# A change to a kernel

A Trainium2 kernel in Tile. Each change is traced through the code before it is run; then its result is given, and at the end why.

## The inputs

From the reference program:

~~~python
D_MODEL = 1024
BATCH = 1
SEQ = 1024
DEPTH = 1
RET_HEADS = 4
RET_HEAD_DIM = 128
RET_WIDTH = RET_HEADS * RET_HEAD_DIM
RET_CHUNK = 128
ROPE_BASE = 10000.0
SGU_GROUPS = 4
SGU_GROUP_DIM = 128
SGU_WIDTH = SGU_GROUPS * SGU_GROUP_DIM
SGU_CHUNK = 128
MIX_WIDTH = RET_WIDTH + SGU_WIDTH
PROJ_WIDTH = 4 * RET_WIDTH + 2 * SGU_WIDTH
D_FF = 2816
CONV_WIDTH = 3
EPS = 1e-6
kernel_name = "hymba_style_retention_sgu_convffn"
_first_inputs = setup_inputs
_narrow_inputs = setup_inputs
_drawn_inputs = setup_inputs
def setup_inputs(seed: int = 0) -> dict:
    key = jax.random.key(seed)
    ks = jax.random.split(key, 16)
    f32 = jnp.float32
    nrm = lambda k, shape, scale: jax.random.normal(k, shape, f32) * scale
    return {
        "x": nrm(ks[0], (BATCH, SEQ, D_MODEL), 1.0),
        "mix_norm_g": 1.0 + nrm(ks[1], (DEPTH, D_MODEL), 0.01),
        "w_in": nrm(ks[2], (DEPTH, D_MODEL, PROJ_WIDTH), D_MODEL ** -0.5),
        "ret_norm_g": 1.0 + nrm(ks[3], (DEPTH, RET_WIDTH), 0.01),
        "sgu_ln_g": 1.0 + nrm(ks[4], (DEPTH, SGU_GROUPS, SGU_GROUP_DIM), 0.01),
        "sgu_ln_b": nrm(ks[5], (DEPTH, SGU_GROUPS, SGU_GROUP_DIM), 0.01),
        "sgu_w_s": nrm(ks[6], (DEPTH, SGU_GROUPS, SGU_CHUNK, SGU_CHUNK), SGU_CHUNK ** -0.5),
        "sgu_b_s": 1.0 + nrm(ks[7], (DEPTH, SGU_GROUPS, SGU_CHUNK), 0.01),
        "w_out": nrm(ks[8], (DEPTH, MIX_WIDTH, D_MODEL), MIX_WIDTH ** -0.5),
        "ffn_norm_g": 1.0 + nrm(ks[9], (DEPTH, D_MODEL), 0.01),
        "w_up": nrm(ks[10], (DEPTH, D_MODEL, 2 * D_FF), D_MODEL ** -0.5),
        "conv_w": nrm(ks[11], (DEPTH, CONV_WIDTH, 2 * D_FF), CONV_WIDTH ** -0.5),
        "conv_b": nrm(ks[12], (DEPTH, 2 * D_FF), 0.01),
        "w_down": nrm(ks[13], (DEPTH, D_FF, D_MODEL), D_FF ** -0.5),
        "final_norm_g": 1.0 + nrm(ks[14], (D_MODEL,), 0.01),
    }
def setup_inputs(seed=0):
    import zlib
    import numpy as np
    out = dict(_first_inputs(seed))
    spreads = {}
    factors = {'mix_norm_g': 5.241,
     'ret_norm_g': 8.0,
     'sgu_ln_g': 8.0,
     'sgu_ln_b': 8.0,
     'sgu_b_s': 8.0,
     'ffn_norm_g': 8.0,
     'conv_b': 8.0,
     'final_norm_g': 5.738}
    for name, (base, spread) in spreads.items():
        noise = np.random.default_rng([zlib.crc32(name.encode()), seed]).standard_normal(out[name].shape)
        drawn = base * np.exp(spread * noise) if base else spread * noise
        out[name] = __import__('jax').numpy.asarray(drawn.astype(out[name].dtype))
    for name, factor in factors.items():
        out[name] = (out[name] * factor).astype(out[name].dtype)
    return out
def setup_inputs(seed=0):
    out = dict(_narrow_inputs(seed))
    wider = {'ret_norm_g': 8.2,
     'sgu_ln_g': 11.4,
     'sgu_ln_b': 10.43,
     'sgu_b_s': 8.06,
     'ffn_norm_g': 5.55,
     'conv_b': 5.52,
     'final_norm_g': 6.42}
    for name, times in wider.items():
        mean = out[name].mean()
        out[name] = (mean + times * (out[name] - mean)).astype(out[name].dtype)
    return out
def setup_inputs(seed=0):
    import zlib
    import numpy as np
    out = dict(_drawn_inputs(seed))
    spreads = {}
    factors = {}
    for name, (base, spread) in spreads.items():
        noise = np.random.default_rng([zlib.crc32(name.encode()), seed]).standard_normal(out[name].shape)
        drawn = base * np.exp(spread * noise) if base else spread * noise
        out[name] = __import__('jax').numpy.asarray(drawn.astype(out[name].dtype))
    for name, factor in factors.items():
        out[name] = (out[name] * factor).astype(out[name].dtype)
    return out
~~~

## The kernel

This version passes the check below. Lines that stand in the diff are not repeated here, as marked.

~~~python
import math
from contextlib import ExitStack
import numpy as np
import concourse.bass as bass
import concourse.tile as tile
from concourse import mybir
from concourse._compat import with_exitstack
F32 = mybir.dt.float32
F32R = mybir.dt.float32r
AF = mybir.ActivationFunctionType
ALU = mybir.AluOpType
P = 128
D = 1024
S = 1024
KT = D // P
NCH = S // P
NH = 4
NG = 4
FF = 2816
FT = FF // P
# ... lines 21 to 27 stand in the diff
    inv = np.power(10000.0, -np.arange(half) / half).astype(f)
    ang = (np.arange(S, dtype=f)[:, None] * inv[None, :]).astype(f)
    cos, sin = np.cos(ang).astype(f), np.sin(ang).astype(f)
    cosT = np.concatenate([cos.T, cos.T], 0)
    sinT = np.concatenate([sin.T, -sin.T], 0)
    lg = np.log(f(1.0) - np.power(f(2.0), f(-5.0) - np.arange(NH, dtype=f))).astype(f)
    pos = np.arange(P, dtype=f)
    diff = pos[None, :] - pos[:, None]
    scale = f(P ** -0.5)
    dm = np.where(diff[None] >= 0, np.exp(lg[:, None, None] * np.maximum(diff, f(0))[None]), f(0)).astype(f)
    maskT = (dm * scale).transpose(1, 0, 2)
    kdec = (np.exp(lg[:, None] * (f(P) - f(1) - pos)[None]).astype(f) * scale).T
    qdec = np.exp(lg[:, None] * (pos + f(1))[None]).astype(f)
# ... lines 41 to 49 stand in the diff
        "cdec": [float(c) for c in cdec],
    }
HC = host_constants()
VEC = {"g1": (0, 8), "g2": (8, 8), "gf": (16, 8), "gr": (24, 4), "lng": (28, 4), "kdec": (32, 4), "cw": (36, 132), "cb": (168, 44)}
NVEC = 212
@with_exitstack
# ... lines 56 to 84 stand in the diff
        wl = wp.tile([P, 8, P], F32R, tag="wl", name=name + "l")
        nc.scalar.activation(wh[:, :n], src, AF.Copy)
# ... lines 87 to 103 stand in the diff
        n = len(r)
# ... lines 105 to 339 stand in the diff
                nc.scalar.activation(sq, y, AF.Square)
            else:
                t = H(f"xq{th}{n}")
                nc.scalar.activation(t, y, AF.Square)
# ... lines 344 to 422 stand in the diff
        nc.vector.tensor_tensor(a, a, b, ALU.mult)
# ... lines 424 to 437 stand in the diff
                    x2[n] = U(f"x2{n}")
# ... lines 439 to 464 stand in the diff
    a = {k: np.asarray(v) for k, v in inputs.items()}
    c = np.ascontiguousarray
    def cols(w, kt):
        j = w.shape[1] // P
        return c(w.reshape(kt, P, j, P).transpose(1, 2, 0, 3))
    def per_part(v):
        return v.reshape(-1, P).T
    x = a["x"][0]
    vec = np.concatenate([
        per_part(a["mix_norm_g"][0]), per_part(a["ffn_norm_g"][0]), per_part(a["final_norm_g"]),
        per_part(a["ret_norm_g"][0]), per_part(a["sgu_ln_g"][0]), HC["kdec"],
        per_part(a["conv_w"][0]), per_part(a["conv_b"][0])], axis=1)
    arrays = {
        "xT": c(x.T.reshape(KT, P, S).transpose(1, 0, 2)),
        "xN": c(x.reshape(NCH, P, D).transpose(1, 0, 2)),
        "w_in": cols(a["w_in"][0], KT),
        "w_out": cols(a["w_out"][0], KT),
        "w_up": cols(a["w_up"][0], KT),
        "w_down": cols(a["w_down"][0], FT),
        "vec": c(vec),
# ... lines 485 to 491 stand in the diff
    out = nc.dram_tensor("out_0", (P, KT, S), F32, kind="ExternalOutput").ap()
    with tile.TileContext(nc, schedule_with_timeline_sim=True) as tc:
        decoder_layer(tc, io, out)
    r = run_bass_kernel_spmd(nc, [{f"in_{k}": v for k, v in arrays.items()}], core_ids=[0])
    o = r.results[0]["out_0"]
    return c(o.transpose(2, 1, 0).reshape(1, S, D))
~~~

## The check

Each version is built for the chip and then run in the instruction-level simulator with its race detector on. The run must end, and the outputs must be finite and agree with the reference within bounds. A version can fail by a data race, a semaphore race, a deadlock, NaN or inf, wrong values, a read of memory that it has not written, or a refusal by the build. The simulator fills memory that was never written with NaN and refuses most reads of bytes that still belong to an earlier tile. Tile gives a tile its slot at its first write; tiles of one tag take their slots in the order in which the code first writes them, while other ready work may be reordered; a deadlock over slots is found when the kernel is built.

## Change 1, to the kernel above

~~~diff
--- before.py
+++ after.py
@@ -21,7 +21,7 @@
 HALF = 512
 EPS = 1e-6
 PAIR = (P, 2, HALF)
-CHUNKS = [(0, 6), (6, 12), (12, 17), (17, 22)]
+CHUNKS = [(0, 6), (6, 12), (12, 18), (18, 22)]
 def host_constants():
     f = np.float32
     half = P // 2
@@ -41,9 +41,8 @@
     cdec = np.exp(lg * f(P)).astype(f)
     tri = (pos[:, None] <= pos[None, :]).astype(f)
     return {
+        "mq": np.ascontiguousarray(np.stack([maskT, np.broadcast_to(qdec[None], (P, NH, P))], 2).astype(f)),
         "rope": np.ascontiguousarray(np.stack([cosT, sinT], 1).astype(f)),
-        "maskT": np.ascontiguousarray(maskT.astype(f)),
-        "qdec": np.ascontiguousarray(np.broadcast_to(qdec[None], (P, NH, P)).astype(f)),
         "kdec": np.ascontiguousarray(kdec.astype(f)),
         "tri": tri,
         "ident": np.eye(P, dtype=f),
@@ -56,29 +55,34 @@
 def decoder_layer(ctx, tc, io, out):
     nc = tc.nc
     cp = ctx.enter_context(tc.tile_pool(name="cp", bufs=1))
-    up = ctx.enter_context(tc.tile_pool(name="up", bufs=35))
-    hp = ctx.enter_context(tc.tile_pool(name="hp", bufs=5))
-    wp = ctx.enter_context(tc.tile_pool(name="wp", bufs=4))
+    up = ctx.enter_context(tc.tile_pool(name="up", bufs=38))
+    hp = ctx.enter_context(tc.tile_pool(name="hp", bufs=4))
+    wp = ctx.enter_context(tc.tile_pool(name="wp", bufs=3))
     sp = ctx.enter_context(tc.tile_pool(name="sp", bufs=2))
     pp = ctx.enter_context(tc.tile_pool(name="pp", bufs=4, space=bass.MemoryType.PSUM))
     dp = ctx.enter_context(tc.tile_pool(name="dp", bufs=1, space=bass.MemoryType.DRAM))
     def U(name, dt=F32, shape=(P, 1024)):
         return up.tile(list(shape), dt, tag="u", name=name)
-    def H(name, dt=F32, shape=(P, 512)):
-        return hp.tile(list(shape), dt, tag="h", name=name)
+    def H(name, shape=(P, 512)):
+        return hp.tile(list(shape), F32, tag="h", name=name)
     def A(name):
-        return pp.tile([P, HALF], F32, tag="acc", name=name)
+        return pp.tile([P, HALF], F32, tag="acc", name=name, bufs=5)
     def M(name, shape=(P, 512)):
-        return pp.tile(list(shape), F32, tag="sm", name=name)
+        return pp.tile(list(shape), F32, tag="sm", name=name, bufs=3)
+    def W(name):
+        return wp.tile([P, 8, P], F32, tag="w", name=name, bufs=4)
     vec = cp.tile([P, NVEC], F32, name="vec")
     ident = cp.tile([P, P], F32, name="ident")
     ones = cp.tile([P, P], F32, name="ones")
+    tri = cp.tile([P, P], F32, name="tri")
     epst = cp.tile([P, 1], F32, name="epst")
     mhalf = cp.tile([P, 8], F32, name="mhalf")
+    rc1 = cp.tile([P, 8], F32, name="rc1")
     def V(key, j=None):
         o, n = VEC[key]
         return vec[:, o:o + n] if j is None else vec[:, o + j:o + j + 1]
     hs = lambda t, h: t[:, h * HALF:(h + 1) * HALF]
+    cut = lambda n: slice(n * P, (n + 1) * P)
     def split_w(src, name):
         n = src.shape[1]
         wh = wp.tile([P, 8, P], F32R, tag="wh", name=name + "h")
@@ -87,17 +91,13 @@
         nc.vector.tensor_tensor(wl[:, :n], src, wh[:, :n].bitcast(F32), ALU.subtract)
         return wh, wl
     def load_w(src, name, n=KT):
-        w = wp.tile([P, 8, P], F32, tag="w", name=name, bufs=5)
+        w = W(name)
         nc.sync.dma_start(w[:, :n], src)
         return split_w(w[:, :n], name)
-    def split(src, name, g=None):
+    def split(src, name):
         h, l = U(name + "h", F32R, src.shape), U(name + "l", F32R, src.shape)
-        if g is None:
-            nc.scalar.activation(h, src, AF.Copy)
-            nc.vector.tensor_tensor(l, src, h.bitcast(F32), ALU.subtract)
-        else:
-            nc.scalar.activation(h, src, AF.Identity, scale=g)
-            nc.vector.scalar_tensor_tensor(l, src, g, h.bitcast(F32), ALU.mult, ALU.subtract)
+        nc.scalar.activation(h, src, AF.Copy)
+        nc.vector.tensor_tensor(l, src, h.bitcast(F32), ALU.subtract)
         return h, l
     def mm(ps, w, r):
         wh, wl = w
@@ -105,235 +105,300 @@
         for k in range(n):
             rh, rl = r[k]
             for t, (a, b) in enumerate(((wh, rh), (wh, rl), (wl, rh))):
-                nc.tensor.matmul(ps, a[:, k], b, start=(k == 0 and t == 0), stop=(k == n - 1 and t == 2))
-    def halves(r, half):
-        return [(hs(h, half), hs(l, half)) for h, l in r]
-    def pairs(r):
-        return [(h[:, m], l[:, m]) for h, l in r for m in range(2)]
-    def project(src, r, name, w=None):
-        if w is None:
-            w = load_w(src, name)
+                a = a[k] if isinstance(a, list) else a[:, k]
+                nc.tensor.matmul(ps, a, b, start=(k == 0 and t == 0), stop=(k == n - 1 and t == 2))
+    def product(ps, w, o, r, start):
+        wh, wl = w
+        for k in range(4):
+            rh, rl = r[k // 2]
+            for t, (a, b) in enumerate(((wh, rh), (wh, rl), (wl, rh))):
+                nc.tensor.matmul(ps, a[:, o + k], b[:, k % 2], start=(start and k == 0 and t == 0), stop=(k == 3 and t == 2), skip_group_check=not start)
+    def UW(name):
+        return U(name, F32, (P, 8, P))
+    def steps(ws, R, name, res, tile=W):
+        wa, wb = ws
+        sub = lambda o, a, b, op=ALU.subtract: nc.vector.tensor_tensor(o, a, b, op)
+        La = split_w(wa, name + "a")
+        yield
+        X, Z = A(name + "X"), A(name + "Z")
+        ra, rb = U(name + "ra"), U(name + "rb")
+        res += [ra, rb]
+        p1 = H(name + "p1")
+        product(X, La, 0, R["R11"], True)
+        nc.scalar.activation(p1, X, AF.Copy)
+        product(Z, La, 4, R["R21"], True)
+        sub(hs(ra, 0), Z, p1, ALU.add)
+        yield
+        s12 = tile(name + "s")
+        sub(s12[:, :4], wb[:, :4], wb[:, 4:], ALU.add)
+        sub(s12[:, 4:], s12[:, :4], wa[:, :4])
+        Ls = split_w(s12, name + "b")
+        yield
+        Y = A(name + "Y")
+        p5, u2 = H(name + "p5"), H(name + "u2")
+        product(Y, Ls, 0, R["T1"], True)
+        nc.scalar.activation(p5, Y, AF.Copy)
+        yield
+        product(X, Ls, 4, R["T2"], False)
+        nc.scalar.activation(u2, X, AF.Copy)
+        yield
+        s34 = tile(name + "t")
+        sub(s34[:, 4:], wa[:, 4:], s12[:, 4:])
+        sub(s34[:, :4], wa[:, :4], wb[:, :4])
+        Lt = split_w(s34, name + "c")
+        yield
+        product(Y, Lt, 4, R["R22"], False)
+        sub(hs(ra, 1), Y, u2, ALU.add)
+        yield
+        product(X, Lt, 0, R["T3"], False)
+        sub(hs(rb, 1), X, p5, ALU.add)
+        yield
+        Lb = split_w(wb[:, 4:], name + "d")
+        yield
+        product(X, Lb, 0, R["T4"], False)
+        nc.scalar.activation(hs(rb, 0), X, AF.Copy)
+        yield
+    def load_pair(srcs, name, tile=W):
+        ws = [tile(f"{name}w{j}") for j in range(2)]
+        for w, src in zip(ws, srcs):
+            nc.sync.dma_start(w, src)
+        return ws
+    def unit(srcs, R, name):
         res = []
-        for half in range(2):
-            ps = A(f"{name}p{half}")
-            mm(ps, w, pairs(r[half]))
-            res.append(ps)
+        for _ in steps(load_pair(srcs, name), R, name, res):
+            pass
         return res
-    wv, wk = [wp.tile([P, 8, P], F32, tag="w", name=f"w{j}0", bufs=5) for j in range(2)]
+    def first_units(blocks, ws, names):
+        r11, r21, r12, r22 = blocks
+        R = {}
+        res = [[], []]
+        g = [steps(w, R, n, r, t) for w, n, r, t in zip(ws, names, res, (W, UW))]
+        def both():
+            for x in g:
+                next(x)
+        def block(key, parts):
+            R[key] = [split(p, f"{key}{j}") for j, p in enumerate(parts)]
+        def sub(eng, o, a, b):
+            for j in range(2):
+                eng.tensor_tensor(o[j], a[j], b[j], ALU.subtract)
+        block("R11", r11)
+        both()
+        block("R21", r21)
+        both()
+        sub(nc.vector, r11, r12, r11)
+        block("T1", r11)
+        sub(nc.gpsimd, r12, r22, r12)
+        both()
+        both()
+        sub(nc.vector, r11, r22, r11)
+        block("T2", r11)
+        both()
+        block("R22", r22)
+        both()
+        both()
+        sub(nc.gpsimd, r21, r21, r11)
+        block("T3", r12)
+        both()
+        block("T4", r21)
+        both()
+        both()
+        return R, res
+    ws0 = [[W("wk0"), W("wq0")], [UW("wv0"), UW("wg0")]]
     raw = [[U(f"x{half}{j}", F32, PAIR) for j in range(4)] for half in range(2)]
     xn = [U(f"xn{n}") for n in range(NCH)]
     rope = [U("cosR"), U("sinR")]
-    mq = U("mq", F32, (P, 2, NH, P))
-    with tc.manual_schedule(engines={mybir.EngineType.SP}):
-        nc.sync.dma_start(vec, io["vec"])
-        nc.sync.dma_start(wv, io["w_in"][:, 8])
-        for half in range(2):
-            for j in range(4):
-                nc.sync.dma_start(raw[half][j], io["xT"][:, 2 * j:2 * j + 2, half * HALF:(half + 1) * HALF])
-            if half == 0:
-                nc.sync.dma_start(wk, io["w_in"][:, 4])
-        for n in range(NCH):
-            nc.sync.dma_start(xn[n], io["xN"][:, n])
-        nc.sync.dma_start(ident, io["ident"])
-        for j in range(2):
-            nc.sync.dma_start(rope[j], io["rope"][:, j])
-        nc.sync.dma_start(mq[:, 0], io["maskT"])
-        nc.sync.dma_start(mq[:, 1], io["qdec"])
-    with tc.manual_schedule(engines={mybir.EngineType.Activation, mybir.EngineType.DVE}):
-        first = [split_w(wv, "wv0")]
-        x = [[], []]
-        for half in range(2):
-            for j in range(4):
-                r = raw[half][j]
-                h, l = U(f"x{half}{j}h", F32R, PAIR), U(f"x{half}{j}l", F32R, PAIR)
-                for m in range(2):
-                    g = V("g1", 2 * j + m)
-                    nc.scalar.activation(h[:, m], r[:, m], AF.Identity, scale=g)
-                    nc.vector.scalar_tensor_tensor(l[:, m], r[:, m], g, h[:, m].bitcast(F32), ALU.mult, ALU.subtract)
-                x[half].append((h, l))
-            if half == 0:
-                first.append(split_w(wk, "wk0"))
     nc.vector.memset(ones, 1.0)
     nc.vector.memset(epst, EPS)
     nc.vector.memset(mhalf, -0.5)
-    def rstd_columns(ss, name):
+    with tc.manual_schedule(engines={mybir.EngineType.SP}):
+        def ldx(half, j):
+            nc.sync.dma_start(raw[half][j], io["xT"][:, 2 * j:2 * j + 2, half * HALF:(half + 1) * HALF])
+        def ldw(u, m, j):
+            nc.sync.dma_start(ws0[u][m], io["w_in"][:, j])
+        nc.sync.dma_start(vec, io["vec"])
+        ldx(0, 0)
+        ldw(0, 0, 4)
+        ldx(0, 1)
+        ldx(0, 2)
+        ldx(0, 3)
+        ldw(1, 0, 8)
+        ldx(1, 0)
+        ldx(1, 1)
+        ldw(0, 1, 0)
+        ldx(1, 2)
+        ldx(1, 3)
+        ldw(1, 1, 12)
+        nc.sync.dma_start(ident, io["ident"])
+        for n in range(NCH):
+            nc.sync.dma_start(xn[n], io["xN"][:, n])
+        for j in range(2):
+            nc.sync.dma_start(rope[j], io["rope"][:, j])
+        nc.sync.dma_start(tri, io["tri"])
+    for half in range(2):
+        for j in range(4):
+            for m in range(2):
+                r = raw[half][j][:, m]
+                if half == 0:
+                    nc.vector.tensor_scalar(r, r, V("g1", 2 * j + m), None, ALU.mult)
+                else:
+                    nc.scalar.activation(r, r, AF.Identity, scale=V("g1", 2 * j + m))
+    R, early = first_units([raw[0][:2], raw[0][2:], raw[1][:2], raw[1][2:]], ws0, ["A0", "B0"])
+    def rstd_columns(ss, width, name):
+        n = ss.shape[1]
         ms = sp.tile([P, 8], F32, tag="ms", name=name + "ms")
-        nc.vector.tensor_scalar(ms, ss, 1.0 / D, EPS, ALU.mult, ALU.add)
+        nc.vector.tensor_scalar(ms[:, :n], ss, 1.0 / width, EPS, ALU.mult, ALU.add)
         rc = sp.tile([P, 8], F32, tag="rc", name=name + "rc")
-        nc.gpsimd.tensor_tensor(rc, ms, mhalf, ALU.pow)
+        nc.gpsimd.tensor_tensor(rc[:, :n], ms[:, :n], mhalf[:, :n], ALU.pow)
         return rc
-    def spread(rc, dst, name):
-        dg = U(name + "dg", F32, (P, 8, P))
-        nc.vector.tensor_tensor(dg, ident.unsqueeze(1).to_broadcast([P, 8, P]), rc.unsqueeze(2).to_broadcast([P, 8, P]), ALU.mult)
-        for half in range(2):
-            ps = M(f"{name}bc{half}")
-            nc.tensor.matmul(ps, ones, dg[:, half * 4:(half + 1) * 4], start=True, stop=True)
-            nc.scalar.activation(hs(dst, half), ps, AF.Copy)
     ss1 = sp.tile([P, 8], F32, tag="ss", name="ss1")
     for n in range(NCH):
         nc.scalar.activation(xn[n], xn[n], AF.Square, accum_out=ss1[:, n:n + 1])
-    rc1 = cp.tile([P, 8], F32, name="rc1")
-    nc.vector.tensor_copy(rc1, rstd_columns(ss1, "r1"))
+    nc.vector.tensor_copy(rc1, rstd_columns(ss1, D, "r1"))
     rb1 = U("rb1")
-    spread(rc1, rb1, "r1")
+    dg = U("dg", F32, (P, 8, P))
+    nc.vector.tensor_tensor(dg, ident.unsqueeze(1).to_broadcast([P, 8, P]), rc1.unsqueeze(2).to_broadcast([P, 8, P]), ALU.mult)
+    for half in range(2):
+        ps = M(f"r1bc{half}")
+        nc.tensor.matmul(ps, ones, dg[:, half * 4:(half + 1) * 4], start=True, stop=True)
+        nc.scalar.activation(hs(rb1, half), ps, AF.Copy)
     for j in range(2):
         nc.vector.tensor_tensor(rope[j], rope[j], rb1, ALU.mult)
     mixd = dp.tile([P, 8, S], F32, name="mixd")
+    chunks = lambda t: t.rearrange("p (n c) -> p n c", c=P)
+    def rotate(t, name):
+        b = U(name + "b")
+        nc.vector.tensor_tensor(b[0:64], t[64:128], rope[1][64:128], ALU.mult)
+        nc.vector.tensor_tensor(b[64:128], t[0:64], rope[1][0:64], ALU.mult)
+        nc.vector.tensor_tensor(t, t, rope[0], ALU.mult)
+        nc.gpsimd.tensor_tensor(t, t, b, ALU.add)
+    def small4(name, f, n=4):
+        ps = M(name, (P, 4, P))
+        for j in range(n):
+            f(ps[:, j], j)
+        return ps
+    def mixed(half):
+        cols = slice(half * HALF, (half + 1) * HALF)
+        rows = [(0, 2), (4, 6), (2, 4), (6, 7)]
+        ld = [U(f"mr{half}{a}", F32, (P, b - a, HALF)) for a, b in rows]
+        for t, (a, b) in zip(ld, rows):
+            nc.sync.dma_start(t, mixd[:, a:b, cols])
+        res = []
+        for t, (a, b) in zip(ld, rows):
+            hi, lo = split(t, f"mx{half}{a}")
+            res += [(hi[:, m], lo[:, m]) for m in range(b - a)]
+        return res
+    MIX = [0, 1, 4, 5, 2, 3, 6, 7]
     for h in range(NH):
-        def rot(ps, name):
-            t = U(name)
-            for half in range(2):
-                a, b = H(f"{name}a{half}"), H(f"{name}b{half}")
-                nc.vector.tensor_tensor(a, ps[half], hs(rope[0], half), ALU.mult)
-                nc.vector.tensor_tensor(b[0:64], ps[half][64:128], hs(rope[1], half)[64:128], ALU.mult)
-                nc.vector.tensor_tensor(b[64:128], ps[half][0:64], hs(rope[1], half)[0:64], ALU.mult)
-                nc.gpsimd.tensor_tensor(hs(t, half), a, b, ALU.add)
-            return t
-        vT = U(f"vT{h}")
-        pv = project(io["w_in"][:, 8 + h], x, f"wv{h}", first[0] if h == 0 else None)
-        for half in range(2):
-            nc.scalar.activation(hs(vT, half), pv[half], AF.Copy)
-        kT = rot(project(io["w_in"][:, 4 + h], x, f"wk{h}", first[1] if h == 0 else None), f"kT{h}")
-        qT = rot(project(io["w_in"][:, h], x, f"wq{h}"), f"qT{h}")
-        v = U(f"v{h}", F32, (P, 8, P))
+        hc = sp.tile([P, 4, P], F32, tag="hc", name=f"hc{h}")
+        nc.sync.dma_start(hc[:, 0:2], io["mq"][:, h])
+        kT, qT = early[0] if h == 0 else unit([io["w_in"][:, 4 + h], io["w_in"][:, h]], R, f"A{h}")
+        rotate(kT, f"k{h}")
+        rotate(qT, f"q{h}")
         kn = U(f"kn{h}", F32, (P, 8, P))
         for half in range(2):
-            pk, pt = M(f"pk{h}{half}", (P, 4, P)), M(f"pvt{h}{half}", (P, 4, P))
-            for j in range(4):
-                n = half * 4 + j
-                nc.tensor.transpose(pk[:, j], kT[:, n * P:(n + 1) * P], ident)
-                nc.tensor.transpose(pt[:, j], vT[:, n * P:(n + 1) * P], ident)
+            pk = small4(f"pk{h}{half}", lambda o, j: nc.tensor.transpose(o, kT[:, cut(half * 4 + j)], ident))
             nc.scalar.activation(kn[:, half * 4:half * 4 + 4], pk, AF.Identity, scale=V("kdec", h))
-            nc.vector.tensor_tensor(v[:, half * 4:half * 4 + 4], pt, rc1[:, half * 4:half * 4 + 4].unsqueeze(2).to_broadcast([P, 4, P]), ALU.mult)
-        qd = U(f"qd{h}", F32, (P, 8, P))
-        nc.gpsimd.tensor_tensor(qd, qT.rearrange("p (n t) -> p n t", t=P), mq[:, 1, h].unsqueeze(1).to_broadcast([P, 8, P]), ALU.mult)
         sT = U(f"sT{h}", F32, (P, 8, P))
         for half in range(2):
-            pS = M(f"pS{h}{half}", (P, 4, P))
+            ps = small4(f"pS{h}{half}", lambda o, j: nc.tensor.matmul(o, kT[:, cut(half * 4 + j)], qT[:, cut(half * 4 + j)], start=True, stop=True))
+            nc.vector.tensor_tensor(sT[:, half * 4:half * 4 + 4], ps, hc[:, 0].unsqueeze(1).to_broadcast([P, 4, P]), ALU.mult)
+        qd = chunks(qT)
+        nc.gpsimd.tensor_tensor(qd, qd, hc[:, 1].unsqueeze(1).to_broadcast([P, 8, P]), ALU.mult)
+        vT, sg = early[1] if h == 0 else unit([io["w_in"][:, 8 + h], io["w_in"][:, 12 + h]], R, f"B{h}")
+        v = chunks(vT)
+        pv = [small4(f"pv{h}{half}", lambda o, j: nc.tensor.transpose(o, vT[:, cut(half * 4 + j)], ident)) for half in range(2)]
+        for half in range(2):
+            nc.vector.tensor_tensor(v[:, half * 4:half * 4 + 4], pv[half], rc1[:, half * 4:half * 4 + 4].unsqueeze(2).to_broadcast([P, 4, P]), ALU.mult)
+        nc.vector.tensor_tensor(sg, sg, rb1, ALU.mult)
+        nc.scalar.activation(sg, sg, AF.Silu)
+        pkv = [small4(f"pkv{h}{half}", lambda o, j: nc.tensor.matmul(o, kn[:, half * 4 + j], v[:, half * 4 + j], start=True, stop=True), 4 - half) for half in range(2)]
+        st = kn
+        for n in range(NCH - 1):
+            src = pkv[n // 4][:, n % 4]
+            if n == 0:
+                nc.vector.tensor_copy(st[:, 0], src)
+            else:
+                nc.vector.scalar_tensor_tensor(st[:, n], st[:, n - 1], HC["cdec"][h], src, ALU.mult, ALU.add)
+        ss = sp.tile([P, 8], F32, tag="ss", name=f"oss{h}")
+        of = U(f"of{h}", F32, (P, 8, P))
+        for half in range(2):
+            lo = half * 4
+            def attend(o, j):
+                n = lo + j
+                nc.tensor.matmul(o, sT[:, n], v[:, n], start=True, stop=(n == 0))
+                if n:
+                    nc.tensor.matmul(o, qd[:, n], st[:, n - 1], start=False, stop=True)
+            po = small4(f"po{h}{half}", attend)
+            on = of[:, lo:lo + 4]
             for j in range(4):
-                n = half * 4 + j
-                nc.tensor.matmul(pS[:, j], kT[:, n * P:(n + 1) * P], qT[:, n * P:(n + 1) * P], start=True, stop=True)
-            nc.vector.tensor_tensor(sT[:, half * 4:half * 4 + 4], pS, mq[:, 0, h].unsqueeze(1).to_broadcast([P, 4, P]), ALU.mult)
-        st = U(f"st{h}", F32, (P, 8, P))
-        for half in range(2):
-            lo, hi = half * 4, min(half * 4 + 4, NCH - 1)
-            pkv = M(f"pkv{h}{half}", (P, 4, P))
-            for n in range(lo, hi):
-                nc.tensor.matmul(pkv[:, n - lo], kn[:, n], v[:, n], start=True, stop=True)
-            for n in range(lo, hi):
-                if n == 0:
-                    nc.vector.tensor_copy(st[:, 1], pkv[:, 0])
-                else:
-                    nc.vector.scalar_tensor_tensor(st[:, n + 1], st[:, n], HC["cdec"][h], pkv[:, n - lo], ALU.mult, ALU.add)
-        pg = project(io["w_in"][:, 12 + h], x, f"wg{h}")
-        sg = U(f"sg{h}")
-        for half in range(2):
-            nc.vector.tensor_tensor(hs(sg, half), pg[half], hs(rb1, half), ALU.mult)
-        nc.scalar.activation(sg, sg, AF.Silu)
-        om = U(f"om{h}")
-        for half in range(2):
-            po = M(f"po{h}{half}", (P, 4, P))
-            for j in range(4):
-                n = half * 4 + j
-                nc.tensor.matmul(po[:, j], v[:, n], sT[:, n], start=True, stop=(n == 0))
-                if n:
-                    nc.tensor.matmul(po[:, j], st[:, n], qd[:, n], start=False, stop=True)
-            pof = po.rearrange("p a b -> p (a b)")
-            o = H(f"o{h}{half}")
-            nc.scalar.activation(o, pof, AF.Copy)
-            sq = H(f"osq{h}{half}")
-            nc.scalar.activation(sq, o, AF.Square)
-            pm = M(f"pm{h}{half}")
-            nc.tensor.matmul(pm, ones, sq, start=True, stop=True)
-            rs = H(f"ors{h}{half}")
-            nc.scalar.activation(rs, pm, AF.Sqrt, scale=1.0 / P, bias=epst)
-            nc.vector.reciprocal(rs, rs)
-            nc.gpsimd.tensor_tensor(o, o, rs, ALU.mult)
-            nc.vector.scalar_tensor_tensor(hs(om, half), o, V("gr", h), hs(sg, half), ALU.mult, ALU.mult)
-        nc.sync.dma_start(mixd[:, h], om)
-    ws = U("ws", F32, (P, 2, NG, P))
-    nc.sync.dma_start(ws[:, 0], io["wsT"])
-    tri = cp.tile([P, P], F32, name="tri")
-    nc.sync.dma_start(tri, io["tri"])
-    nc.vector.tensor_tensor(ws[:, 0], ws[:, 0], tri.unsqueeze(1).to_broadcast([P, NG, P]), ALU.mult)
-    lb = U("lb", F32, (P, 2, NG, P))
-    nc.sync.dma_start(lb[:, 0], io["lnb"].partition_broadcast(P))
-    nc.sync.dma_start(lb[:, 1], io["bs"].partition_broadcast(P))
-    pc = M("pc", (P, NG, P))
-    for g in range(NG):
-        nc.tensor.matmul(pc[:, g], lb[:, 0, g], ws[:, 0, g], start=True, stop=True)
-    nc.vector.tensor_tensor(lb[:, 1], pc, lb[:, 1], ALU.add)
-    for g in range(NG):
-        psv = project(io["w_in"][:, 20 + g], x, f"ws{g}")
-        svT = U(f"svT{g}")
-        for half in range(2):
-            nc.scalar.activation(hs(svT, half), psv[half], AF.Copy)
-        sv = U(f"sv{g}", F32, (P, 8, P))
+                nc.scalar.activation(on[:, j], po[:, j], AF.Square, accum_out=ss[:, lo + j:lo + j + 1])
+            rc = rstd_columns(ss[:, lo:lo + 4], P, f"o{h}{half}")
+            nc.vector.tensor_tensor(on, po, rc[:, :4].unsqueeze(2).to_broadcast([P, 4, P]), ALU.mult)
+            pt = small4(f"pt{h}{half}", lambda o, j: nc.tensor.transpose(o, on[:, j], ident))
+            nc.vector.scalar_tensor_tensor(hs(sg, half), pt.rearrange("p a b -> p (a b)"), V("gr", h), hs(sg, half), ALU.mult, ALU.mult)
+        nc.sync.dma_start(mixd[:, h], sg)
+        g = h
+        ws, cb = hc[:, 2], hc[:, 3]
+        nc.sync.dma_start(ws, io["wsT"][:, g])
+        nc.vector.tensor_tensor(ws, ws, tri, ALU.mult)
+        lb = sp.tile([P, P], F32, tag="lb", name=f"lb{g}", bufs=1)
+        nc.sync.dma_start(lb, io["lnb"][g].partition_broadcast(P))
+        nc.sync.dma_start(cb, io["bs"][g].partition_broadcast(P))
+        pc = M(f"pc{g}", (P, P))
+        nc.tensor.matmul(pc, lb, ws, start=True, stop=True)
+        nc.vector.tensor_tensor(cb, pc, cb, ALU.add)
+        svT, u = unit([io["w_in"][:, 20 + g], io["w_in"][:, 16 + g]], R, f"G{g}")
+        if g == NG - 1:
+            mx = [mixed(0), None]
+        nc.vector.tensor_tensor(u, u, rb1, ALU.mult)
+        nc.scalar.activation(u, u, AF.Gelu)
+        sv = chunks(svT)
+        pt = [small4(f"psv{g}{half}", lambda o, j: nc.tensor.transpose(o, svT[:, cut(half * 4 + j)], ident)) for half in range(2)]
         bst = sp.tile([P, 8, 6], F32, tag="bst", name=f"bst{g}")
         mv = sp.tile([P, 8, 2], F32, tag="mv", name=f"mv{g}")
-        for half in range(2):
-            pt = M(f"psvt{g}{half}", (P, 4, P))
-            for j in range(4):
-                n = half * 4 + j
-                nc.tensor.transpose(pt[:, j], svT[:, n * P:(n + 1) * P], ident)
-            for j in range(4):
-                n = half * 4 + j
-                nc.scalar.activation(sv[:, n], pt[:, j], AF.Gelu, scale=rc1[:, n:n + 1])
+        for n in range(NCH):
+            nc.scalar.activation(sv[:, n], pt[n // 4][:, n % 4], AF.Gelu, scale=rc1[:, n:n + 1])
         for n in range(NCH):
             nc.vector.bn_stats(bst[:, n], sv[:, n])
             nc.vector.bn_aggr(mv[:, n], bst[:, n])
-        ve = sp.tile([P, 8], F32, tag="ve", name=f"ve{g}")
-        nc.vector.tensor_scalar(ve, mv[:, :, 1], EPS, None, ALU.add)
-        rv = sp.tile([P, 8], F32, tag="rv", name=f"rv{g}")
-        nc.gpsimd.tensor_tensor(rv, ve, mhalf, ALU.pow)
+        rv = rstd_columns(mv[:, :, 1], 1.0, f"v{g}")
         for n in range(NCH):
             nc.vector.tensor_scalar(sv[:, n], sv[:, n], mv[:, n, 0:1], rv[:, n:n + 1], ALU.subtract, ALU.mult)
-        m = U(f"m{g}", F32, (P, 8, P))
+        mf = U(f"m{g}", F32, (P, 8, P))
         for half in range(2):
-            pm = M(f"pmx{g}{half}", (P, 4, P))
-            for j in range(4):
-                nc.tensor.matmul(pm[:, j], sv[:, half * 4 + j], ws[:, 0, g], start=True, stop=True)
-            nc.vector.scalar_tensor_tensor(m[:, half * 4:half * 4 + 4], pm, V("lng", g), lb[:, 1, g].unsqueeze(1).to_broadcast([P, 4, P]), ALU.mult, ALU.add)
-        pu = project(io["w_in"][:, 16 + g], x, f"wu{g}")
-        u = U(f"u{g}")
-        for half in range(2):
-            nc.vector.tensor_tensor(hs(u, half), pu[half], hs(rb1, half), ALU.mult)
-        nc.scalar.activation(u, u, AF.Gelu)
-        mf = m.rearrange("p a b -> p (a b)")
-        nc.gpsimd.tensor_tensor(mf, mf, u, ALU.mult)
-        nc.sync.dma_start(mixd[:, 4 + g], mf)
-    mx = [[], []]
-    for half in range(2):
-        mr = [U(f"mr{half}{j}", F32, PAIR) for j in range(4)]
-        for j in range(4):
-            nc.sync.dma_start(mr[j], mixd[:, 2 * j:2 * j + 2, half * HALF:(half + 1) * HALF])
-        for j in range(4):
-            mx[half].append(split(mr[j], f"mx{half}{j}"))
+            m = mf[:, half * 4:half * 4 + 4]
+            pm = small4(f"pmx{g}{half}", lambda o, j: nc.tensor.matmul(o, sv[:, half * 4 + j], ws, start=True, stop=True))
+            nc.vector.scalar_tensor_tensor(m, pm, V("lng", g), cb.unsqueeze(1).to_broadcast([P, 4, P]), ALU.mult, ALU.add)
+            nc.gpsimd.tensor_tensor(hs(u, half), m.rearrange("p a b -> p (a b)"), hs(u, half), ALU.mult)
+        if g < NG - 1:
+            nc.sync.dma_start(mixd[:, 4 + g], u)
     def rstd_rows(sq, name):
-        pm = A(name + "pm")
-        nc.tensor.matmul(pm, ones, sq, start=True, stop=True)
+        n = sq.shape[1]
+        pm = M(name + "pm")
+        nc.tensor.matmul(pm[:, :n], ones, sq, start=True, stop=True)
         rs = H(name)
-        nc.scalar.activation(rs, pm, AF.Sqrt, scale=1.0 / D, bias=epst)
-        nc.vector.reciprocal(rs, rs)
+        nc.scalar.activation(rs[:, :n], pm[:, :n], AF.Sqrt, scale=1.0 / D, bias=epst)
+        nc.vector.reciprocal(rs[:, :n], rs[:, :n])
         return rs
     x2d = dp.tile([P, 8, S], F32, name="x2d")
-    R = {}
-    nrm = [None, None]
-    def split2(parts, name):
-        hl = [split(p, f"{name}{j}") for j, p in enumerate(parts)]
-        R[name] = hl
+    nrm = []
+    m7 = split(u, "mx7")
+    mx[1] = mixed(1)
+    for half in range(2):
+        mx[half].append(tuple(hs(t, half) for t in m7))
     for th in range(2):
         cols = slice(th * HALF, (th + 1) * HALF)
         sq = H(f"sq{th}")
         xr = []
         for n in range(8):
-            w = load_w(io["w_out"][:, n], f"wo{th}{n}")
+            wh, wl = load_w(io["w_out"][:, n], f"wo{th}{n}")
+            w = [[t[:, k] for k in MIX] for t in (wh, wl)]
             if n % 2 == 0:
                 t = U(f"xr{th}{n}", F32, PAIR)
                 nc.sync.dma_start(t, io["xT"][:, n:n + 2, cols])
                 xr.append(t)
             ps = A(f"po{th}{n}")
-            mm(ps, w, pairs(mx[th]))
+            mm(ps, w, mx[th])
             y = xr[-1][:, n % 2]
             nc.vector.tensor_tensor(y, ps, y, ALU.add)
             if n == 0:
@@ -344,79 +409,30 @@
                 nc.vector.tensor_tensor(sq, sq, t, ALU.add)
             if n % 2:
                 nc.sync.dma_start(x2d[:, n - 1:n + 1, cols], xr[-1])
-        rs = rstd_rows(sq, f"r2{th}")
-        nx = []
+        nx = [U(f"nx{th}{j}", F32, PAIR) for j in range(4)]
+        for n in range(8):
+            nc.scalar.activation(nx[n // 2][:, n % 2], xr[n // 2][:, n % 2], AF.Identity, scale=V("g2", n))
+        rs = rstd_rows(sq, f"r2{th}").unsqueeze(1).to_broadcast(list(PAIR))
         for j in range(4):
-            t = U(f"nx{th}{j}", F32, PAIR)
-            for m in range(2):
-                nc.vector.scalar_tensor_tensor(t[:, m], xr[j][:, m], V("g2", 2 * j + m), rs, ALU.mult, ALU.mult)
-            nx.append(t)
-        nrm[th] = nx
-        if th == 0:
-            split2(nx[:2], "R11")
-            split2(nx[2:], "R21")
-    def comb(a, b, name):
-        res = []
-        for j in range(2):
-            t = U(f"{name}{j}", F32, PAIR)
-            nc.vector.tensor_tensor(t, a[j], b[j], ALU.subtract)
-            res.append(t)
-        return res
-    r11, r21, r12, r22 = nrm[0][:2], nrm[0][2:], nrm[1][:2], nrm[1][2:]
-    t1 = comb(r12, r11, "T1")
-    split2(t1, "T1")
-    t2 = comb(r22, t1, "T2")
-    split2(t2, "T2")
-    t3 = comb(r22, r12, "T3")
-    split2(t3, "T3")
-    split2(r22, "R22")
-    t4 = comb(r21, t2, "T4")
-    split2(t4, "T4")
+            (nc.gpsimd if th and j > 1 else nc.vector).tensor_tensor(nx[j], nx[j], rs, ALU.mult)
+        nrm += [nx[:2], nx[2:]]
     gd = dp.tile([P, FT, S], F32, name="gd")
-    def product(ps, w, o, r, start, stop):
-        wh, wl = w
-        for k in range(4):
-            rh, rl = R[r][k // 2]
-            for t, (a, b) in enumerate(((wh, rh), (wh, rl), (wl, rh))):
-                nc.tensor.matmul(ps, a[:, o + k], b[:, k % 2], start=(start and k == 0 and t == 0), stop=(k == 3 and t == 2), skip_group_check=not start)
     def taps(r, i):
         t = U(f"cv{i}")
         nc.scalar.activation(t, r, AF.Identity, scale=V("cw", 88 + i), bias=V("cb", i))
         nc.vector.scalar_tensor_tensor(t[:, 1:], r[:, :S - 1], V("cw", 44 + i), t[:, 1:], ALU.mult, ALU.add)
         nc.vector.scalar_tensor_tensor(t[:, 2:], r[:, :S - 2], V("cw", i), t[:, 2:], ALU.mult, ALU.add)
         return t
+    R, early = first_units(nrm, [load_pair([io["w_up"][:, i], io["w_up"][:, FT + i]], f"u{i}", (W, UW)[i]) for i in range(2)], ["u0", "u1"])
+    def gates(lo, hi):
+        gr = [U(f"gr{i}") for i in range(lo, hi)]
+        for i in range(lo, hi):
+            nc.sync.dma_start(gr[i - lo], gd[:, i])
+        return [split(gr[i - lo], f"g{i}") for i in range(lo, hi)]
     for i in range(FT):
-        wa = wp.tile([P, 8, P], F32, tag="w", name=f"ua{i}", bufs=5)
-        nc.sync.dma_start(wa, io["w_up"][:, i])
-        wb = wp.tile([P, 8, P], F32, tag="w", name=f"ub{i}", bufs=5)
-        nc.sync.dma_start(wb, io["w_up"][:, FT + i])
-        s12 = wp.tile([P, 8, P], F32, tag="w", name=f"us{i}", bufs=5)
-        s34 = wp.tile([P, 8, P], F32, tag="w", name=f"ut{i}", bufs=5)
-        L1 = split_w(wa, f"la{i}")
-        nc.vector.tensor_tensor(s12[:, :4], wb[:, :4], wb[:, 4:], ALU.add)
-        nc.vector.tensor_tensor(s12[:, 4:], s12[:, :4], wa[:, :4], ALU.subtract)
-        L12 = split_w(s12, f"lb{i}")
-        nc.vector.tensor_tensor(s34[:, :4], wa[:, :4], wb[:, :4], ALU.subtract)
-        nc.vector.tensor_tensor(s34[:, 4:], wa[:, 4:], s12[:, 4:], ALU.subtract)
-        L34 = split_w(s34, f"lc{i}")
-        L2 = split_w(wb[:, 4:], f"ld{i}")
-        X, Dp, E = A(f"X{i}"), A(f"D{i}"), M(f"E{i}")
-        ra, rb = U(f"ra{i}"), U(f"rb{i}")
-        p1, p5, u2 = H(f"p1{i}"), H(f"p5{i}"), H(f"u2{i}")
-        product(X, L1, 0, "R11", True, False)
-        nc.scalar.activation(p1, X, AF.Copy)
-        product(Dp, L12, 0, "T1", True, False)
-        nc.scalar.activation(p5, Dp, AF.Copy)
-        product(X, L12, 4, "T2", False, False)
-        nc.scalar.activation(u2, X, AF.Copy)
-        product(E, L1, 4, "R21", True, True)
-        nc.vector.tensor_tensor(hs(ra, 0), E, p1, ALU.add)
-        product(X, L34, 0, "T3", False, False)
-        nc.vector.tensor_tensor(hs(rb, 1), X, p5, ALU.add)
-        product(Dp, L34, 4, "R22", False, True)
-        nc.vector.tensor_tensor(hs(ra, 1), Dp, u2, ALU.add)
-        product(X, L2, 0, "T4", False, True)
-        nc.scalar.activation(hs(rb, 0), X, AF.Copy)
+        ra, rb = early[i] if i < 2 else unit([io["w_up"][:, i], io["w_up"][:, FT + i]], R, f"u{i}")
+        if i == FT - 1:
+            gs0 = gates(*CHUNKS[0])
         a = taps(ra, i)
         nc.scalar.activation(a, a, AF.Silu)
         b = taps(rb, FT + i)
@@ -424,14 +440,9 @@
         nc.sync.dma_start(gd[:, i], a)
     x2 = [None] * 8
     for c, (lo, hi) in enumerate(CHUNKS):
-        gs = []
-        for i in range(lo, hi):
-            gr = U(f"gr{i}")
-            nc.sync.dma_start(gr, gd[:, i])
-            gs.append(split(gr, f"g{i}"))
-        last = c == len(CHUNKS) - 1
         nk = hi - lo
-        if not last:
+        gs = gates(lo, hi) if c else gs0
+        if c < len(CHUNKS) - 1:
             for n in range(8):
                 w = load_w(io["w_down"][:, n, lo:hi], f"wd{c}{n}", nk)
                 if c == 0:
@@ -439,26 +450,41 @@
                     nc.sync.dma_start(x2[n], x2d[:, n])
                 for half in range(2):
                     ps = A(f"pd{c}{n}{half}")
-                    mm(ps, w, halves(gs, half))
+                    mm(ps, w, [(hs(a, half), hs(b, half)) for a, b in gs])
                     nc.vector.tensor_tensor(hs(x2[n], half), ps, hs(x2[n], half), ALU.add)
-        else:
-            for half in range(2):
-                sq3 = H(f"sq3{half}")
-                for n in range(8):
-                    w = load_w(io["w_down"][:, n, lo:hi], f"wd{c}{n}{half}", nk)
-                    ps = A(f"pd{c}{n}{half}")
-                    mm(ps, w, halves(gs, half))
-                    nc.vector.tensor_tensor(hs(x2[n], half), ps, hs(x2[n], half), ALU.add)
-                    if n == 0:
-                        nc.scalar.activation(sq3, hs(x2[n], half), AF.Square)
-                    else:
-                        t = H(f"x3q{n}{half}")
-                        nc.scalar.activation(t, hs(x2[n], half), AF.Square)
-                        nc.gpsimd.tensor_tensor(sq3, sq3, t, ALU.add)
-                rs = rstd_rows(sq3, f"r3{half}")
-                for n in range(8):
-                    nc.vector.scalar_tensor_tensor(hs(x2[n], half), hs(x2[n], half), V("gf", n), rs, ALU.mult, ALU.mult)
-                    nc.sync.dma_start(hs(out[:, n], half), hs(x2[n], half))
+            continue
+        ws = [None] * 8
+        for b0, nb in ((0, 512), (512, 256), (768, 256)):
+            blk = slice(b0, b0 + nb)
+            q = 1024 // nb
+            sq = H(f"sq3{b0}")[:, :nb]
+            ys = []
+            for n in range(8):
+                if b0 == 0:
+                    w = W(f"wd{c}{n}")
+                    nc.sync.dma_start(w[:, :nk], io["w_down"][:, n, lo:hi])
+                    wr = U(f"wdr{n}", F32R, (P, 2, nk, P))
+                    wh, wl = wr[:, 0], wr[:, 1]
+                    nc.scalar.activation(wh, w[:, :nk], AF.Copy)
+                    nc.vector.tensor_tensor(wl, w[:, :nk], wh.bitcast(F32), ALU.subtract)
+                    ws[n] = (wh, wl)
+                ps = A(f"pd{c}{n}{b0}")
+                mm(ps[:, :nb], ws[n], [(a[:, blk], b[:, blk]) for a, b in gs])
+                if n % q == 0:
+                    ys.append(U(f"y{b0}{n}", F32, (P, q, nb)))
+                y = ys[-1][:, n % q]
+                nc.vector.tensor_tensor(y, ps[:, :nb], x2[n][:, blk], ALU.add)
+                t = H(f"x3q{b0}{n}")[:, :nb]
+                if n == 0:
+                    nc.scalar.activation(sq, y, AF.Square)
+                else:
+                    nc.scalar.activation(t, y, AF.Square)
+                    nc.vector.tensor_tensor(sq, sq, t, ALU.add)
+                nc.scalar.activation(y, y, AF.Identity, scale=V("gf", n))
+            rs = rstd_rows(sq, f"r3{b0}")[:, :nb]
+            for i, y in enumerate(ys):
+                nc.vector.tensor_tensor(y, y, rs.unsqueeze(1).to_broadcast([P, q, nb]), ALU.mult)
+                nc.sync.dma_start(out[:, i * q:(i + 1) * q, blk], y)
 def kernel(**inputs):
     import concourse.bacc as bacc
     from concourse.bass_utils import run_bass_kernel_spmd
@@ -485,7 +511,7 @@
         "wsT": c(a["sgu_w_s"][0].transpose(2, 0, 1)),
         "lnb": c(a["sgu_ln_b"][0]),
         "bs": c(a["sgu_b_s"][0]),
-        **{k: HC[k] for k in ("rope", "maskT", "qdec", "tri", "ident")},
+        **{k: HC[k] for k in ("rope", "mq", "tri", "ident")},
     }
     nc = bacc.Bacc("TRN2", target_bir_lowering=False, num_devices=1)
     io = {k: nc.dram_tensor(f"in_{k}", v.shape, F32, kind="ExternalInput").ap() for k, v in arrays.items()}
~~~

### Trace

1. Hunks in order.
- `CHUNKS` becomes 6, 6, 6, 4.
- `mq` replaces `maskT` and `qdec`.
- Pools: u 35 to 38, h 5 to 4, wh/wl 4 to 3, w 5 to 4, acc 5, sm 3.
- `split` loses `g`, and `mm` accepts lists.
- `product`, `steps`, `unit` and `first_units` now serve the input projections too.
- The SP load order is rewritten.
- The retention and SGU loops merge, with in-place v, qd, st, sv and u.
- `mixed`/`MIX` feed w_out.
- `gates` and three column blocks end the kernel.

2. SBUF space, which is near the limit.
- u 38*4096 = 155648. h 4*2048 = 8192. wh, wl 2*3*4096 = 24576. w 4*4096 = 16384. Sum 204800.
- sp: hc 2*2048, lb 512, bst 384, mv 128, ms, rc and ss 64 each: 5312.
- cp: vec 848 (864 padded), three of 512, three of at most 32: 2496.
- Total 212608. The Trainium skill's SBUF page gives 224 less 16 KiB, about 208 KiB; take about 212,800. It fits with about 200 bytes left.
- PSUM is 5 + 3 = 8 banks, which is all of them.

3. Do u slots deadlock in `first_units`?
- First written: wv0, wg0, 8 raw, 8 xn, 2 rope = 20. R11 makes 24, R21 28, two `ra` tiles 30, T1 34, B's s tile 35.
- T2 needs four more, 39. Slots must come from xn. Their Square needs only the xn load and `ss1`, so it is ready work that may be scheduled earlier, though written later. With xn gone T2 stands at 31.
- R22 reaches 35, then r22 is released. B's t tile stays within 38.
- T3 replaces r12 after its split. At T4 the live set is 28 + rope 2 + ra/rb 4 + r21 2 + wg0 1 = 37. Then dg and rb1 follow with 34 held. No cycle appears.

4. Other tags in the two interleaved units.
- H: p1A and p1B are freed inside segment 2; p5A, p5B, u2A, u2B are exactly 4.
- acc: XA, ZA, XB, ZB, YA fill 5; YB takes ZA's slot, free after `sub(hs(ra, 0), Z, p1, ALU.add)`.
- w: wk0, wq0, As, At = 4; B uses UW.
- wh/wl: LaA, LaB, LsA, then LsB takes LaA, whose products are in segment 2. All close.

5. Is each R key present before its product? Ten yields against ten `both()` calls: R11 and R21 before the second, T1 before the fourth, T2 before the fifth, R22 before the seventh, T3 before the eighth, T4 before the tenth. In-place values: r11 = r12-r11 (T1), r12 = r22-r12 (T3), r11 = r22-T1 (T2), r21 = r21-T2 (T4). Each matches the removed `comb` formula, and R21 and R22 are split from unaltered data.

6. Accumulation: X takes R11, T2, T3, T4, with `start` only on the first. The PSUM page says a matmul without `first_mm` adds where the bit is set; X owns its bank, so no other group clears it. The ACT reads between are ordered by Tile dependencies. ra1 = Y + u2 and rb1 = X + p5 agree with the removed lines; the removed `product` ignored its `stop` argument in the same way.

7. Main loop slots: R 28 + rope 2 + rb1 = 31, leaving 7. At h=0 kT, qT, vT, sg are already live (4); kb and qb pass through, kn and sT make 6. kT is released after pS, so `of` fits. Later heads peak at qd, kn, sT, vT, sg, of = 6. G needs svT, u, mf, and sg drains through its DMA. Fits.

8. Retention values.
- `v = chunks(vT)` overwrites the transpose source, but both `pv` banks are filled earlier in code, so the write follows all eight reads.
- `st = kn`: every pkv matmul precedes the first st write. pkv1 fills three of four columns and n=4..6 reads columns 0..2. st[n] is the state after chunk n and attend n reads st[n-1].
- `matmul(o, sT[:, n], v[:, n])` gives token by feature; squares along the free dim divided by P are the head norm; the transpose restores feature by token before `gr` and `sg`.
- qd scales qT after both pS. rotate's input pairs share start partitions and keep the sign table.
- Four groups share a bank, but each ends before the next `start`, so a cleared bit hurts nothing.

9. SGU: `mq` is (P, NH, 2, P), so `[:, h]` fits hc[:, 0:2]. wsT[:, g] is [s, t]; lb.T @ ws gives [feature, t] and `cb` adds the bias. `mv[:, :, 1]` has 8 columns for `rstd_columns`, with width 1.0. Both psv banks are filled before Gelu overwrites svT. Each vector instruction has at most one PSUM tensor; GpSimd touches SBUF only.

10. Is mixd row 7 read unwritten? It is no longer stored, but `mixed` stops at `(6, 7)`; row 7 comes from `split(u, "mx7")`. Rows 0-3 and 4-6 are stored before `mixed(0)` in code. `MIX` 0,1,4,5,2,3,6,7 equals the load order plus 7. Slots: mixed(0) starts after the last unit, so the 28 R slots drain.

11. FFN: nrm is r11, r21, r12, r22 in `first_units` order. rs broadcasts to PAIR. W takes u0 and u1 uses UW, as in step 4; u holds 8 nx in place of raw and no rope. Per i: R 28 + ra, rb, a, b = 32. `gates(0, 6)` needs 18 once R is released; its gd rows 0-5 are long stored.

12. Tail: nk=4, so wdr is 2*4*128*4 = 4096 bytes. x2 8 + gs 8 + wdr 8 + ys 4 = 28 slots. Blocks of 512, 256, 256 cover 1024; q*nb = 1024, so y is 4 KiB. `y` is squared before the gf scale, then multiplied by rs. At n=0 `t` is created and never written; a slot comes only at first write, so it takes none. H needs sq, t and rs of 4.

13. Forecast: no place followed leads to a failure. The tightest points are about 200 spare bytes and the u pool at T2, which relies on the xn squares being scheduled early. The riskiest new access is the in-place `v`/`st` reuse, closed by both `pv` and both `pkv` lists being built before the first overwrite. A pass is expected; the residual doubt is a slot deadlock or a space refusal.

Verdict before the run: it passes the check (chance of passing: 77 in 100).

### Result

The version passed the check.

## Why change 1 passed

A near version deadlocked:

~~~text
DeadlockException: Deadlock detected!
Tile lb1_1172 (needed by I-1173, InstDMACopy from kernel.py::343) is waiting for a slot of tag 'lb' of pool 'sp' (bufs=1); all of that tag's slots are held by lb0_604.
Tile hc2_1369 (needed by I-1370, InstDMACopy from kernel.py::291) is waiting for a slot of tag 'hc' of pool 'sp' (bufs=2); all of that tag's slots are held by hc0_483, hc1_801.
Tile A0t_339 (needed by I-340, InstTensorTensor from kernel.py::118) is waiting for a slot of tag 'w' of pool 'wp' (bufs=4); all of that tag's slots are held by A0s_249, B0s_256, wk0_82, wq0_83.
If the tiles on a line above must be live at the same time, raise bufs= for their tag or give some of them another tag.
[cut]
~~~

From that version to this one:

~~~diff
--- before.py
+++ after.py
@@ -114,5 +114,7 @@
             for t, (a, b) in enumerate(((wh, rh), (wh, rl), (wl, rh))):
                 nc.tensor.matmul(ps, a[:, o + k], b[:, k % 2], start=(start and k == 0 and t == 0), stop=(k == 3 and t == 2), skip_group_check=not start)
-    def steps(ws, R, name, res):
+    def UW(name):
+        return U(name, F32, (P, 8, P))
+    def steps(ws, R, name, res, tile=W):
         wa, wb = ws
         sub = lambda o, a, b, op=ALU.subtract: nc.vector.tensor_tensor(o, a, b, op)
@@ -128,5 +130,5 @@
         sub(hs(ra, 0), Z, p1, ALU.add)
         yield
-        s12 = W(name + "s")
+        s12 = tile(name + "s")
         sub(s12[:, :4], wb[:, :4], wb[:, 4:], ALU.add)
         sub(s12[:, 4:], s12[:, :4], wa[:, :4])
@@ -141,5 +143,5 @@
         nc.scalar.activation(u2, X, AF.Copy)
         yield
-        s34 = W(name + "t")
+        s34 = tile(name + "t")
         sub(s34[:, 4:], wa[:, 4:], s12[:, 4:])
         sub(s34[:, :4], wa[:, :4], wb[:, :4])
@@ -171,5 +173,5 @@
         R = {}
         res = [[], []]
-        g = [steps(w, R, n, r) for w, n, r in zip(ws, names, res)]
+        g = [steps(w, R, n, r, t) for w, n, r, t in zip(ws, names, res, (W, UW))]
         def both():
             for x in g:
@@ -202,5 +204,5 @@
         both()
         return R, res
-    ws0 = [[W("wk0"), W("wq0")], [U("wv0", F32, (P, 8, P)), U("wg0", F32, (P, 8, P))]]
+    ws0 = [[W("wk0"), W("wq0")], [UW("wv0"), UW("wg0")]]
     raw = [[U(f"x{half}{j}", F32, PAIR) for j in range(4)] for half in range(2)]
     xn = [U(f"xn{n}") for n in range(NCH)]
@@ -422,5 +424,5 @@
         nc.vector.scalar_tensor_tensor(t[:, 2:], r[:, :S - 2], V("cw", i), t[:, 2:], ALU.mult, ALU.add)
         return t
-    R, early = first_units(nrm, [load_pair([io["w_up"][:, i], io["w_up"][:, FT + i]], f"u{i}", (W, lambda n: U(n, F32, (P, 8, P)))[i]) for i in range(2)], ["u0", "u1"])
+    R, early = first_units(nrm, [load_pair([io["w_up"][:, i], io["w_up"][:, FT + i]], f"u{i}", (W, UW)[i]) for i in range(2)], ["u0", "u1"])
     def gates(lo, hi):
         gr = [U(f"gr{i}") for i in range(lo, hi)]
~~~

The most fragile place is tag `w` in `first_units`, which interleaves two `steps` generators over four slots. When unit A reaches `sub(s34[:, 4:], wa[:, 4:], s12[:, 4:])`, it still needs `wk0` (`wa`), `wq0` (`wb`, read later by `split_w(wb[:, 4:], name + "d")`) and its own `s12`. That is three slots; the new `s34` is the fourth. The tag is full but closes.

In the near version both units took `s12` from `W`. The message lists exactly that: `A0t_339` waits while `A0s_249, B0s_256, wk0_82, wq0_83` hold all four. `B0s` is released only after unit B's `s34` subtraction reads it, and that instruction writes B's own `w` tile, first written after `A0t`. Nothing can free a slot.

Here `tile(name + "s")` and `tile(name + "t")`, with `(W, UW)` in the `zip`, send unit B's two tiles to tag `u`, which has room once the `xn` tiles are released. The FFN call of `first_units` gets the same protection.

The rule, that tiles of one tag are first written in code order, is Tile's and is stated with the check. The waits on `lb1_1172` and `hc2_1369` are likely knock-on: later work queued behind the stuck unit. The near version gave no program.

On a chip. No chip run of this version is shown, and a pass in the simulator leaves that open.

The trace in hindsight. Step 4 decided it: "w: wk0, wq0, As, At = 4; B uses UW". That is the count the near version breaks.

Recounted: 212608 bytes with about 200 left; 39 `u` tiles at T2 with `xn` held, 31 without; 37 at T4; ten yields against ten `both()` calls; 28 slots in the tail.

Step 13 ranked the space margin, the `u` pool and the `v`/`st` reuse as the risks and passed over the exactly full `w` tag. Step 3 rested on the scheduler running the `xn` squares early; the pass settles that doubt and the space doubt for this build.

To carry over. When two generators that share a tag are interleaved, count the slots both hold at the same yield, including tiles read only later. A tile whose last reader must itself write a later tile of that tag cannot free a slot for an earlier one.
